# A change to a kernel

A Trainium2 kernel in raw Bass. Each change is traced through the code before it is run; then its result is given, and at the end why.

## The inputs

From the reference program:

~~~python
D_MODEL = 1024
BATCH = 1
SEQ = 256
DEPTH = 1
CTX_LEN = 256
GRID_W = 64
EPS = 1e-6
N_MOD = 6
GDN_HEADS = 8
GDN_HEAD_DIM = 128
GDN_WIDTH = GDN_HEADS * GDN_HEAD_DIM
GDN_CHUNK = 64
CONV_SIZE = 3
GLA_HEADS = 4
GLA_KEY_DIM = D_MODEL // 2
GLA_VALUE_DIM = D_MODEL
GLA_DK = GLA_KEY_DIM // GLA_HEADS
GLA_DV = GLA_VALUE_DIM // GLA_HEADS
GLA_GATE_RANK = 16
GLA_GATE_NORMALIZER = 16.0
GLA_CHUNK = 64
N_EXPERTS = 32
TOP_K = 4
D_EXPERT = D_MODEL
SWIGLU_LIMIT = 7.0
SWIGLU_ALPHA = 1.702
MOE_BLOCK = 128
IN_SPLITS = (GDN_WIDTH, GDN_WIDTH, GDN_WIDTH, GDN_WIDTH, 2 * GDN_HEADS, 2 * GDN_HEADS,
             GLA_KEY_DIM, GLA_KEY_DIM, GLA_VALUE_DIM, GLA_VALUE_DIM, 2 * GLA_GATE_RANK, 2 * D_MODEL)
D_IN = 4 * GDN_WIDTH + 4 * GDN_HEADS + 2 * GLA_KEY_DIM + 2 * GLA_VALUE_DIM + 2 * GLA_GATE_RANK + 2 * D_MODEL
F32 = jnp.float32
_first_inputs = first_inputs
_narrow_inputs = first_inputs
D_MIX = D_MODEL
N_HEADS_A = 8
HEAD_DIM_A = 64
Q_BLOCK = 128
N_HEADS_B = 8
def setup_inputs(seed=0):
    out = dict(first_inputs(seed))
    for name, value in second_inputs(seed + 1).items():
        if name != "x":
            out[name + "_2"] = value
    return out
def setup_inputs(seed=0):
    import zlib
    import numpy as np
    out = dict(_drawn_inputs(seed))
    spreads = {}
    factors = {'q_lat_norm_2': 4.714, 'conv_b_2': 6.953}
    for name, (base, spread) in spreads.items():
        noise = np.random.default_rng([zlib.crc32(name.encode()), seed]).standard_normal(out[name].shape)
        drawn = base * np.exp(spread * noise) if base else spread * noise
        out[name] = __import__('jax').numpy.asarray(drawn.astype(out[name].dtype))
    for name, factor in factors.items():
        out[name] = (out[name] * factor).astype(out[name].dtype)
    return out
~~~

## The kernel

This version passes the check below. Parts that the changes do not touch are left out, as marked.

~~~python
import math
from contextlib import ExitStack
import numpy as np
import concourse.bass as bass
from concourse import mybir
P = 128
D = 1024
KT = D // P
L = 256
NTILE = 2 * L // P
EPS = 1e-6
NMOD = 6
HA = 8
# ... lines 14 to 27 left out
HALF = 4
# ... lines 29 to 73 left out
class Filler:
    def __init__(self, s, A, S):
        self.A, self.S = A, S
# ... lines 77 to 80 left out
    def tokens(self, f):
        return slice(0, 2 * L) if f < NWHOLE else slice(L, 2 * L)
# ... lines 83 to 121 left out
def mix_in_stage(nc, A, C, S):
# ... lines 123 to 126 left out
    with Scope(nc, "mix_in_") as s:
# ... lines 128 to 155 left out
        s_cc, s_c, s_z, s_const, s_x, s_gb, s_w, s_w2 = (s.sem("cond_in"), s.sem("cond_silu"), s.sem("cond_zero"), s.sem("tables_in"),
# ... lines 157 to 181 left out
        def span(n):
            return slice(L, 2 * L) if latent(n) else slice(0, 2 * L)
# ... lines 184 to 190 left out
        with nc.Block() as block:
            @block.sync
            def _(sp):
# ... lines 194 to 220 left out
                sp.dma_start(S.g2, A.b_mod[:, 5 * D:6 * D].to_broadcast([P, D])).then_inc(s_gb, 16)
# ... lines 222 to 251 left out
            def _(act):
# ... lines 253 to 278 left out
                act.wait_ge(s_z, 1)
# ... lines 280 to 336 left out
                for c in (slice(0, HA), slice(HA, 2 * HA)):
# ... lines 338 to 455 left out
            def _(v):
                link = Chain(v, s_v)
                done = {"taps": 0}
                def convolve(n):
# ... lines 460 to 462 left out
                    for dr, dc in TAPS:
                        for j in range(2):
                            t = 2 * unit_at(n) + j
                            out = S.pq[:, t, :] if image_only else S.pkv[:, t - 8, :]
                            for image in ((True,) if image_only or dr else (True, False)):
                                cols = slice(L, 2 * L) if image else slice(0, L)
# ... lines 469 to 485 left out
                v.memset(ccolp[:], 0.0).then_inc(s_z, 1)
# ... lines 487 to 582 left out
def delta_scan_stage(nc, A, C, S):
# ... lines 584 to 586 left out
    d2, g2 = range(2), range(HA // HALF)
    heads = [slice(HALF * g, HALF * g + HALF) for g in g2]
    BATCH = [(d, g) for g in g2 for d in d2]
    PAIRS = (((0, 1), (2, 3)), ((3, 2), (1, 0)))
    FIRST = (slice(0, 64), slice(64, 128))
    SECOND = (slice(64, 128), slice(0, 64))
    LC = {(d, b): 32 * (b % 2) for d in d2 for b in range(NB)}
    TLB = ((0, 1, 2), (3, 2, 1))
    def quad(b):
        return slice(BLK * b, BLK * b + BLK)
# ... lines 597 to 599 left out
    USES += [("v", t, g) for t in range(NTILE) for g in g2]
    USES += [("kn", h) for h in range(HA)]
    USES += [("qn", b) for b in range(HA // 2)]
    for t in range(NTILE):
        USES += [(kind, t, g) for kind in (("kg", "qg") if t >= 2 else ("kg",)) for g in g2]
    USES += [("k", t, g) for t in range(NTILE) for g in g2]
# ... lines 606 to 618 left out
    with Scope(nc, "delta_scan_") as s:
# ... lines 620 to 652 left out
        s_x0, s_z = s.sem("x_start"), s.sem("tl_zeroed")
# ... lines 654 to 674 left out
        with nc.Block() as block:
            @block.sync
            def _(sp):
# ... lines 678 to 685 left out
                for f in range(F0, 12):
# ... lines 687 to 690 left out
                    if f == 5:
                        for g in g2:
# ... lines 693 to 724 left out
            def _(act):
# ... lines 726 to 736 left out
                for g in g2:
# ... lines 738 to 754 left out
                for t in range(NTILE):
                    for g in g2:
# ... lines 757 to 821 left out
            def _(v):
                for g in g2:
                    v.tensor_tensor(sq[:, heads[g]], k[:, heads[g]], k[:, heads[g]], ALU.mult).then_inc(s_sqk, 1)
                for t in range(NTILE):
                    for g in g2:
                        b = see(v, ("v", t, g))
                        v.tensor_copy(v_[:, heads[g], t * P:(t + 1) * P], b[:]).then_inc(freesem(("v", t, g)), 1)
                for g in g2:
                    v.wait_ge(s_rtk, g + 1)
                    v.tensor_tensor(k[:, heads[g]], k[:, heads[g]], sq[:, heads[g]], ALU.mult).then_inc(s_nk, 1)
                for t in range(NTILE):
# ... lines 833 to 837 left out
                    if t >= 2:
                        for g in g2:
# ... lines 840 to 843 left out
                    for g in g2:
# ... lines 845 to 855 left out
                m.then_inc(s_z, 1)
                v.wait_ge(s_bl, 32)
                v.wait_ge(s_x0, 2)
                for n in range(BLK - 1):
                    for d in d2:
                        j = n if d == 0 else BLK - 1 - n
                        c, i = (slice(0, j + 1), slice(j + 1, BLK)) if d == 0 else (slice(j, BLK), slice(0, j))
# ... lines 863 to 868 left out
                    for d in d2:
                        j = n if d == 0 else BLK - 1 - n
                        c, i = (slice(0, j + 1), slice(j + 1, BLK)) if d == 0 else (slice(j, BLK), slice(0, j))
# ... lines 872 to 925 left out
            def _(pe):
# ... lines 927 to 933 left out
                for t in range(NTILE):
                    for g in g2:
# ... lines 936 to 947 left out
                for t in range(NTILE):
                    for kind in (("kg", "qg") if t >= 2 else ("kg",)):
                        for g in g2:
# ... lines 951 to 962 left out
                for t in range(NTILE):
                    for g in g2:
# ... lines 965 to 967 left out
                pe.wait_ge(s_z, 1)
# ... lines 969 to 1053 left out
def linear_attention_stage(nc, A, C, S):
# ... lines 1055 to 1072 left out
    with Scope(nc, "linear_") as s:
# ... lines 1074 to 1102 left out
        s_z, s_w, s_ln, s_l, s_gt, s_gc, s_rest, s_gl = (s.sems(n, 2) for n in (
            "z_biased", "exp_abs", "softplus", "log_gate", "tile_sums", "chunk_sums", "exponent", "end_decay"))
        s_ex, s_m = s.sems("exped", 2), s.sems("scaled", 2)
# ... lines 1106 to 1124 left out
        with nc.Block() as block:
# ... lines 1126 to 1148 left out
            def _(pe):
# ... lines 1150 to 1172 left out
                for d in d2:
                    pe.wait_ge(s_m[d], 2)
# ... lines 1175 to 1192 left out
                for d in d2:
                    for c, (kk, qq) in enumerate(((ka[d], qa[d]), (kc[d], qc[d]))):
                        pe.wait_ge(s_m[d], 4 + 2 * c)
# ... lines 1196 to 1221 left out
            def _(act):
# ... lines 1223 to 1259 left out
                for d in d2:
                    act.wait_ge(s_rest[d], 1)
                    act.wait_ge(s_m[d], 1)
                    act.activation(z[d][:], w[d][:], ACT.Exp, scale=IG).then_inc(s_ex[d], 1)
                    copy_fill(F0 + 8 + d)
                for d in d2:
# ... lines 1266 to 1268 left out
                    act.wait_ge(s_m[d], 2)
# ... lines 1270 to 1273 left out
                for d in d2:
                    act.wait_ge(s_rest[d], 3)
                    act.wait_ge(s_m[d], 3)
                    exp_of(d, 0, gc[d][:], IG)
                    act.wait_ge(s_m[d], 4)
# ... lines 1279 to 1288 left out
            def _(v):
# ... lines 1290 to 1304 left out
                def times(d, dst, e, x, sc, n):
                    v.wait_ge(s_ex[d], n)
                    v.scalar_tensor_tensor(dst, e, sc, x, ALU.mult, ALU.mult).then_inc(s_m[d], 1)
# ... lines 1308 to 1340 left out
                lat = slice(L, 2 * L)
# ... lines 1342 to 1367 left out
def merge_route_stage(nc, A, C, S):
    with Scope(nc, "merge_") as s:
# ... lines 1370 to 1389 left out
        (s_in, s_pz, s_wo, s_x, s_sq, s_ss, s_v, s_rt, s_sil, s_ya, s_pa, s_t, s_y, s_z, s_xs, s_rs, s_tr, s_h, s_xt, s_xta, s_ln, s_sqb, s_pb) = (
# ... lines 1391 to 1394 left out
        s_rw, s_tab, s_wa, s_rb, s_br, s_l, s_e, s_p, s_r, s_m = (s.sem(n) for n in (
# ... lines 1396 to 1400 left out
        with nc.Block() as block:
# ... lines 1402 to 1450 left out
            def _(g):
                g.tensor_tensor(sq[:], S.oa[:], S.oa[:], ALU.mult).then_inc(s_sq, 1)
                for b in (S.wgt, S.mask, S.pos, S.posp):
                    g.memset(b[:], 0.0).then_inc(s_m, 1)
                g.wait_ge(s_pa, 2)
                g.memset(S.acc, 0.0)
            @block.scalar
            def _(act):
# ... lines 1459 to 1481 left out
                for t in range(2):
                    act.wait_ge(s_z, 2 * t + 2)
# ... lines 1484 to 1570 left out
            def _(v):
# ... lines 1572 to 1596 left out
                for b in range(4):
# ... lines 1598 to 1601 left out
                    c = slice(2 * b, 2 * b + 2)
# ... lines 1603 to 1605 left out
                def update(t, h):
                    c = slice(512 * h, 512 * h + 512)
# ... lines 1608 to 1610 left out
                    v.tensor_tensor(S.x[:, t, c], S.x[:, t, c], S.xn[:, t, c], ALU.add).then_inc(s_z, 1)
# ... lines 1612 to 1628 left out
                v.wait_ge(s_m, 4)
# ... lines 1630 to 1666 left out
def expert_stage(nc, A, C, S):
# ... lines 1668 to 1671 left out
    with Scope(nc, "expert_") as s:
# ... lines 1673 to 1705 left out
        with nc.Block() as block:
# ... lines 1707 to 1747 left out
            def _(v):
# ... lines 1749 to 1761 left out
                def add(it, q):
                    v.wait_ge(s_sc, it * 4 + (q + 1))
                    a = S.acc[:, q // 2, 512 * (q % 2):512 * (q % 2) + 512]
# ... lines 1765 to 1841 left out
            def _(pe):
                halves = (slice(0, SLOTS), slice(SLOTS, P))
# ... lines 1844 to 1853 left out
                def ups(it, odd):
                    pe.wait_ge(s_xT, it + 1)
                    pe.wait_ge(s_bs, it + 1)
                    for j in range(2):
                        x = slice(j * SLOTS, (j + 1) * SLOTS)
# ... lines 1859 to 1957 left out
def second_layer_stage(nc, A, C, S, out):
# ... lines 1959 to 1961 left out
    with Scope(nc, "attend_") as s:
        ring = Cut(S.ring[:].rearrange("p a n -> p (a n)"))
        wi = ring(3, KT, 512)
        proj = ring(2, IN2)
        bias = ring(H2, 2, L)
        first = ring.at
        qz, ka = ring(H2, L), ring(H2 // 2, L)
        wu = bias.rearrange("p h t n -> p (h t n)").rearrange("p (z k n) -> p z k n", z=2, k=KT)
        wd = ring.flat[:, first:first + 2 * D].rearrange("p (z n) -> p z n", z=2)
        late = Cut(wi.rearrange("p a k n -> p (a k n)"))
        wo, qb, kb = late(KT, D), late(H2, L)[0:HQ], late(H2, L)[0:HQ]
        last = Cut(wi.rearrange("p a k n -> p (a k n)"))
        last.at = KT * D
        cv, ge, ac, zo = last(2, 2, L), last(2, L), last(2, L), last(2, D)
        turned = Cut(S.work)
        hT, cT = turned(KT, L), turned(5, L)
        again = Cut(S.work)
        pr, prT = again(2, 2, L), again(2, 4, P)
        hT2, xn2 = again(KT, L), S.x
        wukv = Cut(S.ob[:].rearrange("p k n -> p (k n)"))(2, 2 * WA)
        y = Cut(S.ob[:].rearrange("p k n -> p (k n)"))(2, 2, WA)
        qc = Cut(S.fill.w[:].rearrange("p a k n -> p (a k n)"))(2, H2, HQ)
        part = Cut(S.fill.w[:].rearrange("p a k n -> p (a k n)"))(2, 2, 512)
        kc = Cut(S.xn[:].rearrange("p a n -> p (a n)"))(2, H2, HQ)
        yo = S.xn
        half = Cut(S.oa[:].rearrange("p k n -> p (k n)"))
        vb, gpost = half(2, H2, HD), half(D)
        gf = S.fill.o[:].rearrange("p a n -> p (a n)")
        sc = Cut(gf)(2, 2, L)
        yT = S.h2T
        late0 = Cut(S.late[:].rearrange("p a n -> p (a n)"))
        wuq, gpost2 = late0(3, H2 * HQ), late0(D)
        junk, gcol = s.sb("junk", [P, D]), s.sb("gcol", [P, 2 * KT + 5 + KT])
        gg, stat, rstd, warm = s.sb("gg", [P, KT]), s.sb("stat", [P, 18]), s.sb("rstd", [P, 16]), s.sb("warm", [P, 1])
        gcol2, taps = s.sb("gcol2", [P, KT]), s.sb("cw", [P, FT, 8])
        zero = s.sb("zero", [P, 512], BF16)
        rr = s.sb("rr", [P, 2])
        rope = s.sb("rope", [P, 2, 2, ROPE // 2])
        t1, t2 = s.sb("t1", [P, H2, ROPE // 2]), s.sb("t2", [P, H2, ROPE // 2])
        r1 = s.sb("r1", [P, 4, ROPE // 2])
        mx, rs = s.sb("mx", [P, 2, 2]), s.sb("rs", [P, 2, 2, H2])
        bank = [s.ps(f"bank{n}", [P, 4, P]) for n in range(8)]
        flat = lambda b: bank[b][:].rearrange("p a n -> p (a n)")
        pS = [bank[n][:].rearrange("p (r a) n -> p r (a n)", r=2) for n in range(2)]
        pT, pO, pY = [bank[2], bank[3]], [flat(n).rearrange("p (h n) -> p h n", n=HD) for n in (4, 5)], [bank[6], bank[7]]
        pu, py, pt = [bank[n][:].rearrange("p (r a) n -> p r (a n)", r=2) for n in (2, 3)], (0, 1, 6, 7), (4, 5)
        s_w = s.sems("w_in", 3)
        u_in, d_in = s.sems("up_in", 2), s.sems("down_in", 2)
        d_free = s.sems("down_used", 2)
        up, conv, gel, hidden = s.sems("up_done", 2), s.sems("conv_done", 2), s.sems("gelu_done", 2), s.sems("hid_done", 2)
        (s_g2, s_ze, s_x2, s_xr, s_xn, s_t2, s_l2, s_h2, s_k, s_yd, s_zs, s_zr, s_zd, s_out, s_ra) = (s.sem(n) for n in (
            "ffn_gains_in", "zeroed_sums", "x2_done", "x2_roots", "xn2_done", "x2_turned", "hT2_low", "hT2_high", "taps",
            "down_done", "out2_squares", "out2_roots", "out2_done", "stored", "root_chain"))
        (s_gc, s_gf, s_up, s_bias, s_wo, s_z, s_m, s_gg, s_t, s_ha, s_hd, s_p, s_c, s_sq, s_rt, s_n, s_xd, s_rr) = (s.sem(n) for n in (
            "gains_in", "final_gain_in", "up_in", "key_bias_in", "wo_in", "z_done", "scaled", "gains_joined", "z_turned", "hT_low",
            "hT_high", "projected", "copied", "squares", "roots", "norms", "x_done", "scale_done"))
        (s_lt, s_ct, s_u, s_qe, s_v, s_d, s_q, s_zq, s_qa, s_q2, s_qb, s_kb) = (s.sem(n) for n in (
            "latents_turned", "latents_copied", "up_done", "up_copied", "chain", "turned_by_angle", "q_turned", "zeroed",
            "q_copied", "latent_q_turned", "latent_q_copied", "latent_k_copied"))
        (s_s, s_b, s_ng, s_e, s_pt, s_pc, s_o, s_r, s_y, s_ys, s_yr, s_yt, s_tc, s_f, s_po, s_yo, s_os, s_or, s_on) = (
            s.sem(n) for n in (
                "scores", "biased", "negmax", "exped", "turned", "turned_copied", "o_done", "recip", "y_done", "y_squares",
                "y_roots", "y_turned", "y_copied", "first_part", "out_done", "joined", "out_squares", "out_roots",
                "out_norms"))
        STEPS = [(a, t, c) for a in range(2) for t in range(2) for c in range(H2 // 2)]
        with nc.Block() as block:
            @block.sync
            def _(sp):
                def block_in(v):
                    c, n = BLOCKS[v]
                    sp.dma_start(wi[:, v % 3, :, 0:n], A.w_in_2[:, c:c + n]
                                 .rearrange("(k p) n -> p k n", p=P)).then_inc(s_w[v % 3], 16)
                sp.dma_start(gcol[:], A.gains2_col).then_inc(s_gc, 16)
                block_in(0)
                sp.dma_start(gf, A.final_norm_g.to_broadcast([P, D])).then_inc(s_gf, 16)
                block_in(1)
                block_in(2)
                sp.dma_start(wuq, A.w_uq.rearrange("(k p) n -> p k n", p=P)).then_inc(s_up, 16)
                sp.dma_start(wukv, A.w_ukv.rearrange("(k p) n -> p k n", p=P)).then_inc(s_up, 16)
                sp.dma_start(rope[:], A.rope).then_inc(s_up, 16)
                sp.wait_ge(s_p, 2)
                block_in(3)
# ... lines 2044 to 2050 stand in the diff
                sp.dma_start(gcol2[:], A.norm_ffn_pre_col).then_inc(s_g2, 16)
                sp.dma_start(taps[:], A.conv_2_col).then_inc(s_g2, 16)
                sp.dma_start(gpost2, A.norm_ffn_post.to_broadcast([P, D])).then_inc(s_g2, 16)
                def up_in(z, u):
                    sp.dma_start(wu[:, z], A.w_up_units[bass.ds(u, 1)].rearrange("u p k n -> p (u k) n")).then_inc(u_in[z], 16)
                def down_in(z, r):
                    sp.dma_start(wd[:, z, :], A.w_down_2[bass.ds(r, P), :]).then_inc(d_in[z], 16)
                sp.wait_ge(s_e, 8)
                for z in range(2):
                    up_in(z, z)
                for z in range(2):
                    down_in(z, z * P)
                with sp.Fori(0, FT // 2 - 1) as i:
                    for z in range(2):
                        sp.wait_ge(up[z], i + 1)
                        up_in(z, i * 2 + (2 + z))
                        sp.wait_ge(d_free[z], i + 1)
                        down_in(z, i * (2 * P) + (2 + z) * P)
                for q in range(4):
                    t, c = q // 2, slice(512 * (q % 2), 512 * (q % 2) + 512)
                    sp.wait_ge(s_zd, q + 1)
                    sp.dma_start(out[0, t * P:(t + 1) * P, c], zo[:, t, c]).then_inc(s_out, 16)
                sp.wait_ge(s_out, 64)
            @block.gpsimd
            def _(g):
                g.memset(qz, 0.0).then_inc(s_zq, 1)
                g.memset(zero[:], 0.0).then_inc(s_ze, 1)
            @block.tensor
            def _(pe):
                def project(v, t):
                    c, n = BLOCKS[v]
                    g = 2 * v + t
                    pe.wait_ge(s_w[v % 3], 16 * (v // 3 + 1))
                    if v == 0:
                        pe.wait_ge(s_ha, t + 1)
                        pe.wait_ge(s_hd, t + 1)
                    if g >= 4:
                        pe.wait_ge(s_c, g - 3)
                    for k in range(KT):
                        m = pe.matmul(flat(4 + g % 4)[:, 0:n], hT[:, k, t * P:(t + 1) * P], wi[:, v % 3, k, 0:n],
                                      start=(k == 0), stop=(k == KT - 1))
                    m.then_inc(s_p, 1)
                def expand(t):
                    pe.wait_ge(s_up, 48)
                    pe.wait_ge(s_ct, 5)
                    if t:
                        pe.wait_ge(s_qe, 2)
                    for g in range(2):
                        for k in range(3):
                            m = pe.matmul(flat(g)[:, 0:4 * HQ], cT[:, k, t * P:(t + 1) * P],
                                          wuq[:, k, 4 * HQ * g:4 * HQ * (g + 1)], start=(k == 0), stop=(k == 2))
                    m.then_inc(s_u, 1)
                    for g in range(2):
                        for k in range(2):
                            m = pe.matmul(flat(2 + g), cT[:, 3 + k, t * P:(t + 1) * P],
# ... lines 2106 to 2113 stand in the diff
                for v in range(3):
                    for t in range(2):
                        project(v, t)
                pe.wait_ge(s_c, 4)
                for k in range(5):
                    for t in range(2):
                        m = pe.transpose(bank[k // 2][:, 2 * (k % 2) + t, :],
                                         proj[:, t, 3 * WA + k * P:3 * WA + (k + 1) * P], C.ident)
                    m.then_inc(s_lt, 1)
                for t in range(2):
                    project(3, t)
                expand(0)
                project(4, 0)
                expand(1)
                project(4, 1)
                pe.wait_ge(s_qe, 4)
                pe.wait_ge(s_c, 8)
                for t in range(2):
                    for x in range(2):
                        for c in range(4):
                            m = pe.transpose(bank[2 * t + x][:, c, :],
                                             proj[:, t, x * WA + c * P:x * WA + (c + 1) * P], C.ident)
                        m.then_inc(s_q, 1)
                pe.wait_ge(s_d, 2)
                pe.wait_ge(s_c, 10)
                for n in range(8):
                    x, t, g = n // 4, (n // 2) % 2, n % 2
                    if n == 4:
                        pe.wait_ge(s_qa, 4)
                    for h in range(4):
                        m = pe.transpose(bank[(n + 4) % 8][0:HQ, h, :], (qc, kc)[x][:, t, 4 * g + h, :], C.ident)
                    m.then_inc(s_q2, 1)
                def scores(n):
                    a, t, c = STEPS[n]
                    if n >= 2:
                        pe.wait_ge(s_e, n - 1)
                    for r in range(2):
                        h = 2 * c + r
                        if a == 0:
                            m = pe.matmul(pS[n % 2][:, r, :], qz[:, h, t * P:(t + 1) * P], ka[:, c, :],
                                          start=True, stop=True)
                        else:
                            m = pe.matmul(pS[n % 2][:, r, :], qb[:, h, t * P:(t + 1) * P], kb[:, h, :],
                                          start=True, stop=True)
                    m.then_inc(s_s, 1)
                def turn(n):
                    pe.wait_ge(s_e, n + 1)
                    if n >= 2:
                        pe.wait_ge(s_pc, n - 1)
                    for r in range(2):
                        for k in range(2):
                            m = pe.transpose(pT[n % 2][:, 2 * r + k, :], pr[:, n % 2, r, k * P:(k + 1) * P], C.ident)
                    m.then_inc(s_pt, 1)
                def values(n):
                    a, t, c = STEPS[n]
                    pe.wait_ge(s_pc, n + 1)
                    if c == 0 and n >= 8:
                        pe.wait_ge(s_y, n // 4 - 1)
                    for r in range(2):
                        h = 2 * c + r
                        for k in range(2):
                            val = proj[:, k, 2 * WA + h * HD:2 * WA + (h + 1) * HD] if a == 0 else vb[:, k, h, :]
                            m = pe.matmul(pO[(n // 4) % 2][:, h, :], prT[:, n % 2, 2 * r + k, :], val,
                                          start=(k == 0), stop=(k == 1))
                    m.then_inc(s_o, 1)
                def turn_out(a, t, b):
                    pe.wait_ge(s_y, 2 * a + t + 1)
                    for k in range(4):
                        m = pe.transpose(b[:, k, :], y[:, t, a, k * P:(k + 1) * P], C.ident)
                    m.then_inc(s_yt, 1)
                def multiply(a, t, h, b):
                    pe.wait_ge(s_tc, 2 * a + t + 1)
                    for k in range(4):
                        m = pe.matmul(b[:].rearrange("p a n -> p (a n)"), yT[:, 4 * a + k, t * P:(t + 1) * P],
                                      wo[:, 4 * a + k, 512 * h:512 * h + 512], start=(k == 0), stop=(k == 3))
                    m.then_inc(s_po, 1)
                pe.wait_ge(s_qb, 4)
                pe.wait_ge(s_kb, 4)
                for n in range(len(STEPS) + 2):
                    if n < len(STEPS):
# ... lines 2194 to 2204 left out
                turn_out(1, 1, pT[1])
                multiply(1, 0, 0, bank[4])
                multiply(1, 0, 1, bank[5])
                multiply(0, 1, 0, bank[6])
                multiply(0, 1, 1, bank[7])
                pe.wait_ge(s_tc, 4)
                multiply(1, 1, 0, bank[2])
                multiply(1, 1, 1, bank[3])
                pe.wait_ge(s_ze, 1)
                pe.wait_ge(s_f, 4)
                for b in py:
                    pe.matmul(flat(b), zero[:, 0:P], zero[:], start=True, stop=False)
                def turn_x(t):
                    pe.wait_ge(s_xn, t + 1)
                    pe.wait_ge(s_yo, 2)
                    if t:
                        pe.wait_ge(s_l2, 1)
                        pe.wait_ge(s_h2, 1)
                    for h in range(2):
                        for k in range(4):
                            m = pe.transpose(bank[pt[h]][:, k, :], xn2[:, t, (4 * h + k) * P:(4 * h + k + 1) * P], C.ident)
                        m.then_inc(s_t2, 1)
                def ups_half(z, t):
                    pe.wait_ge(u_in[z], 16)
                    pe.wait_ge(s_l2, t + 1)
                    pe.wait_ge(s_h2, t + 1)
                    pe.wait_ge(s_yo, 4)
                    for g in range(2):
                        for k in range(KT):
                            m = pe.matmul(pu[z][:, g, t * P:(t + 1) * P], wu[:, z, k, g * P:(g + 1) * P],
                                          hT2[:, k, t * P:(t + 1) * P], start=(k == 0), stop=(k == KT - 1))
                    return m
                def ups(z, landed):
                    pe.wait_ge(u_in[z], landed)
                    for g in range(2):
                        for k in range(KT):
                            m = pe.matmul(pu[z][:, g, :], wu[:, z, k, g * P:(g + 1) * P], hT2[:, k, :],
                                          start=(k == 0), stop=(k == KT - 1))
                    m.then_inc(up[z], 1)
                def downs(z, n, last=False):
                    pe.wait_ge(d_in[z], n * 16)
                    pe.wait_ge(hidden[z], n)
                    for t in range(2):
                        for h in range(2):
                            m = pe.matmul(flat(py[2 * t + h]), ac[:, z, t * P:(t + 1) * P], wd[:, z, 512 * h:512 * h + 512],
                                          start=False, stop=last, skip_group_check=not last)
                        if last:
                            m.then_inc(s_yd, 1)
                    if not last:
                        m.then_inc(d_free[z], 1)
                turn_x(0)
                ups_half(0, 0)
                ups_half(1, 0)
                turn_x(1)
                for z in range(2):
                    ups_half(z, 1).then_inc(up[z], 1)
                with pe.Fori(0, FT // 2 - 1) as i:
                    for z in range(2):
                        downs(z, i + 1)
                        ups(z, i * 16 + 32)
                downs(0, FT // 2)
                downs(1, FT // 2, True)
            def copy_turned(act, n):
                act.wait_ge(s_pt, n + 1)
                if n >= 2:
                    act.wait_ge(s_o, n - 1)
                act.activation(prT[:, n % 2], pT[n % 2][:], ACT.Copy).then_inc(s_pc, 1)
            @block.scalar
            def _(act):
                def square(src, c):
                    act.activation(junk[:, 0:src.shape[1]], src, ACT.Square, accum_out=stat[:, c:c + 1]).then_inc(s_sq, 1)
                def low(t):
                    act.wait_ge(s_t, 2 * t + 1)
                    for k in range(4):
                        m = act.activation(hT[:, k, t * P:(t + 1) * P], bank[2 * t][:, k, :], ACT.Copy, scale=gg[:, k:k + 1])
                    m.then_inc(s_ha, 1)
                def copy(v, t):
                    c, n = BLOCKS[v]
                    g = 2 * v + t
                    act.wait_ge(s_p, g + 1)
                    act.activation(proj[:, t, c:c + n], flat(4 + g % 4)[:, 0:n], ACT.Copy,
                                   scale=rr[:, t:t + 1]).then_inc(s_c, 1)
                act.activation(warm[:], C.eps[:], ACT.Sqrt)
                act.wait_ge(s_z, 1)
# ... lines 2289 to 2295 stand in the diff
                act.wait_ge(s_n, 2)
                act.activation(rstd[:, 0:2], stat[:, 0:2], ACT.Sqrt).then_inc(s_rt, 1)
                for t in range(2):
                    act.wait_ge(s_xd, t + 1)
                    act.wait_ge(s_sq, 2 + t)
                    square(X[:, t, :], 10 + t)
                act.wait_ge(s_n, 4)
                act.activation(rstd[:, 10:12], stat[:, 10:12], ACT.Sqrt).then_inc(s_rt, 1)
                act.wait_ge(s_rr, 1)
                for v in range(2):
                    for t in range(2):
                        copy(v, t)
                act.wait_ge(s_c, 4)
                for t in range(2):
                    act.wait_ge(s_sq, 4 + 2 * t)
                    square(proj[:, t, 3 * WA:3 * WA + QL], 2 + t)
                    act.wait_ge(s_sq, 5 + 2 * t)
                    square(proj[:, t, 3 * WA + QL:3 * WA + QL + KVL], 4 + t)
                for t in range(2):
                    copy(2, t)
                act.wait_ge(s_n, 6)
                act.activation(rstd[:, 2:6], stat[:, 2:6], ACT.Sqrt).then_inc(s_rt, 1)
                for v in range(3, 5):
                    for t in range(2):
                        copy(v, t)
                act.wait_ge(s_zq, 1)
                for t in range(2):
                    act.wait_ge(s_q, 2 * t + 1)
                    for c in range(4):
                        for r in range(2):
                            m = act.activation(qz[r * HD:(r + 1) * HD, 2 * c + r, t * P:(t + 1) * P],
                                               bank[2 * t][r * HD:(r + 1) * HD, c, :], ACT.Copy)
                    m.then_inc(s_qa, 1)
                    act.wait_ge(s_q, 2 * t + 2)
                    act.activation(ka[:, :, t * P:(t + 1) * P], bank[2 * t + 1][:], ACT.Copy).then_inc(s_qa, 1)
                for n in range(4, 8):
                    t, g = (n // 2) % 2, n % 2
                    act.wait_ge(s_q2, n + 1)
                    act.activation(kb[:, 4 * g:4 * g + 4, t * P:(t + 1) * P], bank[(n + 4) % 8][0:HQ, :, :],
                                   ACT.Copy).then_inc(s_kb, 1)
                def square_out(a, t):
                    act.wait_ge(s_y, 2 * a + t + 1)
                    act.wait_ge(s_ys, 2 * a + t + 1)
                    act.activation(junk[:, 0:WA], y[:, t, a, :], ACT.Square,
                                   accum_out=stat[:, 6 + 2 * t + a:7 + 2 * t + a]).then_inc(s_ys, 1)
                for n, (a, t, c) in enumerate(STEPS):
                    act.wait_ge(s_ng, n + 1)
                    if n >= 2:
                        act.wait_ge(s_pt, n - 1)
                    scale = 1.0 if a == 0 else HQ ** -0.5
                    src = sc[:, n % 2] if a == 0 else pS[n % 2]
                    for r in range(2):
                        m = act.activation(pr[:, n % 2, r, :], src[:, r, :], ACT.Exp, bias=mx[:, n % 2, r:r + 1],
                                           scale=scale, accum_out=rs[:, a, t, 2 * c + r:2 * c + r + 1])
                    m.then_inc(s_e, 1)
                    if n >= 1:
                        copy_turned(act, n - 1)
                    if n in (10, 14):
                        if n == 10:
                            act.wait_ge(s_sq, 8)
                            act.sem_inc(s_ys, 1)
                        square_out(0, n // 14)
                copy_turned(act, len(STEPS) - 1)
                for t in range(2):
                    square_out(1, t)
                act.wait_ge(s_ys, 5)
                act.activation(rstd[:, 6:10], stat[:, 6:10], ACT.Sqrt, scale=1.0 / WA, bias=C.eps[:]).then_inc(s_or, 1)
                act.wait_ge(s_yr, 1)
                def parted(t):
                    for h in range(2):
                        act.wait_ge(s_po, (1, 5)[t] + h)
                        act.activation(part[:, t, h, :], flat((0, 6)[t] + h), ACT.Copy,
                                       scale=rstd[:, 6 + 2 * t:7 + 2 * t]).then_inc(s_f, 1)
                def root_of(src, c, ready, n, sem):
                    act.wait_ge(*ready)
                    act.activation(junk[:], src, ACT.Square, accum_out=stat[:, c:c + 1]).then_inc(s_ys, 1)
                    act.wait_ge(s_ys, n)
                    act.activation(rstd[:, c:c + 1], stat[:, c:c + 1], ACT.Sqrt, scale=1.0 / D, bias=C.eps[:]).then_inc(sem, 1)
                def low_x(t):
                    act.wait_ge(s_g2, 48)
                    act.wait_ge(s_t2, 2 * t + 1)
                    for k in range(4):
                        m = act.activation(hT2[:, k, t * P:(t + 1) * P], bank[pt[0]][:, k, :], ACT.Copy, scale=gcol2[:, k:k + 1])
                    m.then_inc(s_l2, 1)
                parted(0)
                root_of(yo[:, 0, :], 10, (s_yo, 2), 6, s_or)
                parted(1)
                root_of(X[:, 0, :], 12, (s_x2, 1), 7, s_xr)
                low_x(0)
                root_of(yo[:, 1, :], 11, (s_yo, 4), 8, s_or)
                root_of(X[:, 1, :], 13, (s_x2, 2), 9, s_xr)
                low_x(1)
                with act.Fori(0, FT // 2) as i:
                    for z in range(2):
                        act.wait_ge(conv[z], i + 1)
                        act.activation(ge[:, z, :], cv[:, z, 0, :], ACT.Gelu_apprx_tanh).then_inc(gel[z], 1)
                act.activation(warm[:], C.eps[:], ACT.Sqrt)
                for t in range(2):
                    act.wait_ge(s_yd, t + 1)
                    for h in range(2):
                        q = 2 * t + h
                        if q:
                            act.wait_ge(s_zs, q)
                        act.activation(junk[:, 0:512], flat(py[q]), ACT.Square, scale=1.0 / 32,
                                       accum_out=stat[:, 14 + q:15 + q]).then_inc(s_zs, 1)
                    act.wait_ge(s_zr, 2 * t + 1)
                    act.activation(rstd[:, 14 + t:15 + t], stat[:, 14 + 2 * t:15 + 2 * t], ACT.Sqrt).then_inc(s_ra, 1)
            @block.vector
            def _(v):
                link = Chain(v, s_v)
                norm = Chain(v, s_n)
                def high(t):
                    v.wait_ge(s_t, 2 * t + 2)
                    for k in range(4, 8):
                        m = v.tensor_scalar(hT[:, k, t * P:(t + 1) * P], bank[2 * t + 1][:, k - 4, :], gg[:, k:k + 1], None,
# ... lines 2411 to 2419 stand in the diff
                v.wait_ge(s_gg, 1)
                high(0)
                high(1)
                v.wait_ge(s_sq, 2)
# ... lines 2424 to 2430 stand in the diff
                v.wait_ge(s_sq, 4)
                norm(v.tensor_scalar(stat[:, 10:12], stat[:, 10:12], 1.0 / D, EPS, ALU.mult, ALU.add))
                norm(v.reciprocal(stat[:, 10:12], stat[:, 10:12]))
                v.wait_ge(s_rt, 2)
                v.tensor_tensor(rr[:], rstd[:, 0:2], rstd[:, 10:12], ALU.mult).then_inc(s_rr, 1)
                v.wait_ge(s_sq, 8)
                v.tensor_scalar(stat[:, 2:4], stat[:, 2:4], 1.0 / QL, EPS, ALU.mult, ALU.add)
                norm(v.tensor_scalar(stat[:, 4:6], stat[:, 4:6], 1.0 / KVL, EPS, ALU.mult, ALU.add))
                norm(v.reciprocal(stat[:, 2:6], stat[:, 2:6]))
                for k in range(5):
                    v.wait_ge(s_lt, min(5, k // 2 * 2 + 2))
                    v.tensor_scalar(cT[:, k, :], flat(k // 2)[:, (k % 2) * L:(k % 2 + 1) * L],
                                    gcol[:, KT + k:KT + k + 1], None, ALU.mult).then_inc(s_ct, 1)
                v.wait_ge(s_rt, 3)
                for t in range(2):
                    cos, sin = rope[:, 0, t, :], rope[:, 1, t, :]
                    v.wait_ge(s_u, 2 * t + 1)
                    for g in range(2):
                        src = flat(g)[:, 0:4 * HQ].rearrange("p (h n) -> p h n", n=HQ)
                        m = v.tensor_scalar(qc[:, t, 4 * g:4 * g + 4, :], src, rstd[:, 2 + t:3 + t], None, ALU.mult)
                    m.then_inc(s_qe, 1)
                    v.wait_ge(s_u, 2 * t + 2)
                    for g in range(2):
                        src = flat(2 + g).rearrange("p (h n) -> p h n", n=NOPE + HD)
                        v.tensor_scalar(kc[:, t, 4 * g:4 * g + 4, 0:NOPE], src[:, :, 0:NOPE], rstd[:, 4 + t:5 + t], None,
                                        ALU.mult)
                        m = v.tensor_scalar(vb[:, t, 4 * g:4 * g + 4, :], src[:, :, NOPE:], rstd[:, 4 + t:5 + t], None,
                                            ALU.mult)
                    m.then_inc(s_qe, 1)
                    v.wait_ge(s_up, 48)
                    v.wait_ge(s_qe, 2 * t + 2)
                    def turn(dst, x1, x2, c, s_, a, b):
                        h = ROPE // 2
                        v.tensor_tensor(a, x2, s_, ALU.mult)
                        link(v.tensor_tensor(b, x1, s_, ALU.mult))
                        v.tensor_tensor(dst[..., 0:h], x1, c, ALU.mult)
                        link(v.tensor_tensor(dst[..., h:], x2, c, ALU.mult))
                        v.tensor_tensor(dst[..., 0:h], dst[..., 0:h], a, ALU.subtract)
                        link(v.tensor_tensor(dst[..., h:], dst[..., h:], b, ALU.add))
                    h = ROPE // 2
                    kr = proj[:, t, IN2 - ROPE:]
                    kd = r1[:, 2:4, :].rearrange("p a n -> p (a n)")
                    turn(kd, kr[:, 0:h], kr[:, h:], cos, sin, r1[:, 0, :], r1[:, 1, :])
                    link(v.tensor_copy(kc[:, t, :, NOPE:], wide(kd, H2)))
                    x1, x2 = qc[:, t, :, NOPE:NOPE + h], qc[:, t, :, NOPE + h:]
                    cw, sw = wide(cos, H2), wide(sin, H2)
                    v.tensor_tensor(t1[:], x2, sw, ALU.mult)
                    link(v.tensor_tensor(t2[:], x1, sw, ALU.mult))
                    v.tensor_tensor(x1, x1, cw, ALU.mult)
                    link(v.tensor_tensor(x2, x2, cw, ALU.mult))
                    v.tensor_tensor(x1, x1, t1[:], ALU.subtract)
                    v.tensor_tensor(x2, x2, t2[:], ALU.add).then_inc(s_d, 1)
                for n in range(4):
                    t, g = n // 2, n % 2
                    v.wait_ge(s_q2, n + 1)
                    v.tensor_copy(qb[:, 4 * g:4 * g + 4, t * P:(t + 1) * P], bank[n + 4][0:HQ, :, :]).then_inc(s_qb, 1)
                def take(g):
                    a, t = g // 2, g % 2
                    v.wait_ge(s_o, 4 * g + 4)
                    v.reciprocal(rs[:, a, t, :], rs[:, a, t, :]).then_inc(s_r, 1)
                    v.wait_ge(s_r, g + 1)
                    v.tensor_tensor(y[:, t, a, :].rearrange("p (h n) -> p h n", n=HD), pO[g % 2],
                                    deep(rs[:, a, t, :], HD), ALU.mult).then_inc(s_y, 1)
                def gain(a, t, b):
                    v.wait_ge(s_yt, 2 * a + t + 1)
                    for k in range(4):
                        kk = 4 * a + k
                        m = v.tensor_scalar(yT[:, kk, t * P:(t + 1) * P], b[:, k, :], gcol[:, KT + 5 + kk:KT + 6 + kk], None,
                                            ALU.mult)
                    m.then_inc(s_tc, 1)
                v.wait_ge(s_bias, 16)
                nb = 0
                for n, (a, t, c) in enumerate(STEPS):
                    v.wait_ge(s_s, n + 1)
                    if n >= 2:
                        v.wait_ge(s_e, n - 1)
                    if a == 0:
                        v.scalar_tensor_tensor(sc[:, n % 2], pS[n % 2], HD ** -0.5, bias[:, 2 * c:2 * c + 2, t, :],
                                               ALU.mult, ALU.add).then_inc(s_b, 1)
                        nb += 1
# ... lines 2511 to 2582 left out
                for t in range(2):
# ... lines 2584 to 2588 left out
                    for h in range(2):
                        q, c = 2 * t + h, slice(512 * h, 512 * h + 512)
# ... lines 2591 to 2595 left out
def build(nc, A, out):
    with Scope(nc) as s:
        C, S = Bag(), Bag()
# ... lines 2599 to 2601 left out
        S.a2, S.b2 = s.sb("a2", [P, KT]), s.sb("b2", [P, KT])
        S.g = s.sb("gates", [P, 2, D])
        S.g1, S.g2 = S.g[:, 0, :], S.g[:, 1, :]
        with Scope(nc) as mix:
# ... lines 2606 to 2627 left out
            S.acc = S.oa[:].rearrange("p (a b) n -> p a (b n)", a=2)
# ... lines 2629 to 2704 left out
    which = np.tile(np.eye(NE, dtype=np.float32), (3, 2))
# ... lines 2706 to 2734 left out
~~~

## The check

Each version is built for the chip and then run in the instruction-level simulator with its race detector on. The run must end, and the outputs must be finite and agree with the reference within bounds. A version can fail by a data race, a semaphore race, a deadlock, NaN or inf, wrong values, a read of memory that it has not written, or a refusal by the build. The simulator fills memory that was never written with NaN and refuses most reads of bytes that still belong to an earlier tile.

## Change 1, to the kernel above

~~~diff
--- before.py
+++ after.py
@@ -2044,7 +2044,7 @@
                 sp.dma_start(bias, A.key_bias).then_inc(s_bias, 16)
                 sp.wait_ge(s_p, 4)
                 block_in(4)
-                sp.wait_ge(s_z, 2)
+                sp.wait_ge(s_z, 4)
                 sp.dma_start(gpost, A.norm_mix_post.to_broadcast([P, D])).then_inc(s_wo, 16)
                 sp.wait_ge(s_p, 10)
                 sp.dma_start(wo, A.w_o.rearrange("(k p) n -> p k n", p=P)).then_inc(s_wo, 16)
@@ -2106,8 +2106,8 @@
                                           wukv[:, k, 512 * g:512 * (g + 1)], start=(k == 0), stop=(k == 1))
                     m.then_inc(s_u, 1)
                 for t in range(2):
-                    pe.wait_ge(s_z, t + 1)
                     for h in range(2):
+                        pe.wait_ge(s_z, 2 * t + h + 1)
                         for k in range(4):
                             m = pe.transpose(bank[2 * t + h][:, k, :], S.x[:, t, (4 * h + k) * P:(4 * h + k + 1) * P], C.ident)
                         m.then_inc(s_t, 1)
@@ -2289,7 +2289,7 @@
                 square(S.x[:, 0, :], 0)
                 act.wait_ge(s_gg, 1)
                 low(0)
-                act.wait_ge(s_z, 2)
+                act.wait_ge(s_z, 4)
                 act.wait_ge(s_sq, 1)
                 square(S.x[:, 1, :], 1)
                 low(1)
@@ -2411,9 +2411,11 @@
                                             ALU.mult)
                     m.then_inc(s_hd, 1)
                 for t in range(2):
-                    v.tensor_tensor(S.acc[:, t, :], S.acc[:, t, :], S.g2, ALU.mult).then_inc(s_m, 1)
-                    v.wait_ge(s_m, t + 1)
-                    v.tensor_tensor(S.x[:, t, :], S.x[:, t, :], S.acc[:, t, :], ALU.add).then_inc(s_z, 1)
+                    for h in range(2):
+                        c = slice(512 * h, 512 * h + 512)
+                        v.tensor_tensor(S.acc[:, t, c], S.acc[:, t, c], S.g2[:, c], ALU.mult).then_inc(s_m, 1)
+                        v.wait_ge(s_m, 2 * t + h + 1)
+                        v.tensor_tensor(S.x[:, t, c], S.x[:, t, c], S.acc[:, t, c], ALU.add).then_inc(s_z, 1)
                     if t == 0:
                         v.wait_ge(s_gc, 16)
                         v.tensor_tensor(gg[:], gcol[:, 0:KT], gcol[:, 2 * KT + 5:], ALU.mult).then_inc(s_gg, 1)
@@ -2424,7 +2426,7 @@
                 norm(v.tensor_scalar(stat[:, 0:2], stat[:, 0:2], 1.0 / D, EPS, ALU.mult, ALU.add))
                 norm(v.reciprocal(stat[:, 0:2], stat[:, 0:2]))
                 v.wait_ge(s_gf, 16)
-                v.wait_ge(s_z, 2)
+                v.wait_ge(s_z, 4)
                 v.wait_ge(s_rt, 1)
                 for t in range(2):
                     v.scalar_tensor_tensor(X[:, t, :], S.x[:, t, :], rstd[:, t:t + 1], gf, ALU.mult, ALU.mult).then_inc(s_xd, 1)
~~~

### Trace

1. The hunks, in order.
 - Sync queue: the wait before the `gpost` load goes from `s_z` 2 to 4. `gpost` lies in `S.oa`.
 - TensorE: `pe.wait_ge(s_z, t + 1)`, once per t, becomes `pe.wait_ge(s_z, 2 * t + h + 1)`, once per half. It touches `bank[2 * t + h]`, `S.x` and `s_t`.
 - ScalarE: the wait before `square(S.x[:, 1, :], 1)` goes from 2 to 4.
 - VectorE: the multiply by `S.g2` and the add into `S.x` are split into two 512-column halves. `s_m` and `s_z` now each rise four times.
 - VectorE: the wait before the `X` instructions goes from 2 to 4.

2. Vector producer by hand.
 - t=0, h=0: `c` is 0:512. The multiply writes `S.acc[:, 0, 0:512]` and takes `s_m` to 1. The wait is 2*0+0+1 = 1. The add writes `S.x[:, 0, 0:512]` and takes `s_z` to 1.
 - t=0, h=1: `c` is 512:1024, `s_m` goes to 2, the wait is 2, and the add writes `S.x[:, 0, 512:1024]` and takes `s_z` to 2.
 - t=1, h=0: `s_m` 3, wait 3, `s_z` 3 for `S.x[:, 1, 0:512]`.
 - t=1, h=1: `s_m` 4, wait 4, `s_z` 4 for `S.x[:, 1, 512:1024]`.
 Each add waits for its own product, so the same-engine read-after-write that the Trainium skill's VectorE page says needs a semaphore is covered. All three operands of each instruction have shape [128, 512], and `S.g2[:, c]` is a slice of `S.g[:, 1, :]`, which is D = 1024 wide. Shapes and operands are legal.

3. Does the `gg` multiply still sit between the tiles? `if t == 0:` is outside the h loop. It runs once, after `s_z` 2 is issued, and raises `s_gg` to 1. `high` on VectorE and `low` on ScalarE wait for `s_gg` 1. Its own inputs are guarded by `v.wait_ge(s_gc, 16)`. No count changes there.

4. Transposes. Does each read only finished columns?
 - t=0, h=0: wait 1, k = 0..3 read columns 0:512 of tile 0, which is what `s_z` 1 covers.
 - t=0, h=1: wait 2, columns 512:1024 of tile 0, covered by `s_z` 2.
 - t=1, h=0: wait 3, columns 0:512 of tile 1.
 - t=1, h=1: wait 4, columns 512:1024 of tile 1.
 Banks are 0, 1, 2, 3 as before, and `s_t` still reaches 1 to 4, one per bank. `low(t)` waits 2t+1 and `high(t)` waits 2t+2. These match the banks they read, `bank[2 * t]` and `bank[2 * t + 1]`. Closed.

5. The Sync load. `gpost` is cut from `S.oa`, and `S.acc` is a view of `S.oa`. The last read of `S.acc` is the add of t=1, h=1, which raises `s_z` to 4. The new wait for 4 stands behind that read. A wait left at 2 would have covered only tile 0; the hunk changes it. Closed for this reader.

6. The ScalarE queue, from its first printed instructions:
 - `act.activation(warm[:], C.eps[:], ACT.Sqrt)`, which touches neither `S.x` nor `s_z`
 - `act.wait_ge(s_z, 1)`, an unchanged line directly above the third hunk
 - `square(S.x[:, 0, :], 0)`, the first context line of that hunk
 - `act.wait_ge(s_gg, 1)`, `low(0)`, then `act.wait_ge(s_z, 4)`.
 The question is whether `s_z` 1 still means that all of tile 0 is written. Before the change, the first increment came from the add over `S.x[:, 0, :]`, 1024 columns. Now, by step 2, it comes from the add over columns 0:512 only.

7. What does `square` read? Its body is `act.activation(junk[:, 0:src.shape[1]], src, ACT.Square, accum_out=stat[:, c:c + 1])`, with `src` = `S.x[:, 0, :]`, so all 1024 columns, and the sum goes to `stat[:, 0:1]`. Columns 512:1024 are written by the add of h=1, which raises `s_z` to 2. ScalarE has waited only for 1.

8. Might something else order them?
 - `act.wait_ge(s_gg, 1)` would cover it, because `gg` is produced after the second half, but it comes after `square`.
 - `low(0)` waits on `s_t` 1, also later.
 - `act.wait_ge(s_z, 4)` is later still, before tile 1.
 - `square` has no wait of its own inside.
 The reverse direction has no wait either: between `s_z` 1 and the h=1 add, VectorE waits only for `s_m` 2, its own product. So nothing makes the add wait for ScalarE or ScalarE wait for the add.

9. Timing of the overlap. After `s_z` 1, VectorE still has to multiply 512 fp32 columns, wait for `s_m` 2, and then add 512 columns. The Trainium skill's VectorE page gives fp32 `tensor_tensor` as (N+151)/0.96 ns, about 691 ns for N = 512, so the second add would finish about 1.4 µs after `s_z` 1. ScalarE starts its 1024-column read at `s_z` 1, and the ScalarE page's rate is 0.833 ns per element plus 186 to 280 ns, so it reads the second half roughly 0.6 to 1.1 µs in. The read meets old or partly updated columns. Those columns hold the earlier finite residual, so this read does not bring NaN. The sum in `stat[:, 0:1]` would miss the expert contribution over half a row, which shifts the norm of tile 0's rows.

10. The remaining places.
 - `v.wait_ge(s_z, 4)` before the `X` instructions covers both halves of both tiles.
 - `square(S.x[:, 1, :], 1)` stands behind `s_z` 4, so tile 1 is complete. `s_sq` counts are untouched.
 - No wait exceeds four for `s_z` or `s_m` in the printed code, and VectorE is their only printed incrementer, in order. No wait is left without its increment, so no hang appears. Other waits on `s_m` in the omitted tail of the stage are not shown and are not judged.
 - No new buffer is added, so space does not change.

11. Weighing. One fault is certain on every schedule: the unchanged `act.wait_ge(s_z, 1)` now guards only the first half, while `square(S.x[:, 0, :], 0)` reads both. ScalarE's read and VectorE's write of `S.x[:, 0, 512:1024]` have no ordering between them. Slightly wrong norms would follow from it, but the race detector meets the unordered pair first. The forecast is a data race on SBUF, ahead of any value comparison.

Verdict before the run: it fails with a data race (chance of passing: 3 in 100).

### Result

The version failed with a data race.

~~~text
RaceCondition: Single-core race (core 0)
WRITE(x) without proper synchronization with prior op READ(x) which is Activation instruction #631, but this WRITE is only synchronized with Activation instructions through #629.
Prior Instruction I-9177 : ACT Activation wait:S[attend_z_done]>=1 out=[dt.float32@attend_junk_set:[[1024, 128], [1, 1024]], dt.float32@attend_stat_set:[[18, 128], [1, 1]]] in=[dt.float32@x_set:[[2048, 128], [1, 1024]], 0, 1, 0] func=ActivationFunctionType.Square  update:S[attend_squares]++1
Current Instruction I-9460 : DVE TensorTensor wait:S[attend_scaled]>=2 out=[dt.float32@x_set+512:[[2048, 128], [1, 512]]] in=[dt.float32@x_set+512:[[2048, 128], [1, 512]], dt.float32@oa_set+512:[[2048, 128], [1, 512]]] op=AluOpType.add  update:S[attend_z_done]++1
~~~

## Trying a fix

Steps 6 to 8 already found this fault. The READ is instruction I-9177, the `Square` behind `attend_z_done` >= 1, over 1024 columns; the WRITE is I-9460, the add at `x_set+512` behind `attend_scaled` >= 2. The repair needs `square(S.x[:, 0, :], 0)` behind `s_z` 2.

~~~diff
--- before.py
+++ after.py
@@ -2286,5 +2286,5 @@
                                    scale=rr[:, t:t + 1]).then_inc(s_c, 1)
                 act.activation(warm[:], C.eps[:], ACT.Sqrt)
-                act.wait_ge(s_z, 1)
+                act.wait_ge(s_z, 2)
                 square(S.x[:, 0, :], 0)
                 act.wait_ge(s_gg, 1)
~~~

Count 2 of `s_z` comes from the add over columns 512:1024 of tile 0, and the add before it raised count 1, so the square reads a finished tile. VectorE reaches both adds without waiting for this square, so no cycle forms. The split transposes and the waits for 4 match their producers. What remains is a left-out line that waits on `s_m` or `s_z` with an old count, which looks unlikely. Chance of passing: 93 in 100.

The patched version passed the check.

The run confirms that `act.wait_ge(s_z, 2)` removes the race and that no other place fails the check; the patched version was not run on a chip. The patch cures the fault and adds no more order than a read of 1024 columns needs. The split adds and per-half transposes stay, and the printed code shows no other place to mend.

## Why change 1 failed

The deciding rule is that a count covers only what was written before its increment. It comes from the code's counts, together with the architecture page of the Trainium skill, by which engines meet only at semaphores. Before the change, the first increment followed an add over the whole tile, so a wait for 1 was enough.

A chip would be harmed too: the Square can read columns 512:1024 before or during the add and put a wrong sum in `stat[:, 0:1]`. The size of that error is not run.

The trace in hindsight. The forecast was right, and steps 6 to 8 decided it; they hold. Recounted, 691 ns twice is about 1.4 µs, and the read reaches the second half at about 0.6 to 0.7 µs and ends at about 1.0 to 1.1 µs; these times are estimates, not run. The message settles the pair and the missing order. Step 10 left the omitted tail of the stage unjudged; the patched version, which differs by one wait, shows that nothing there fails the check.

To carry over. When one producer instruction is split into parts that each raise the same semaphore, recompute every wait on that semaphore, including unchanged ones outside or at the edge of a hunk, against the columns its reader touches. Here a wait for 1 had to become 2.
